# A change to a kernel

A Trainium2 kernel in raw Bass. Each change is traced through the code before it is run; then its result is given, and at the end why.

## The inputs

From the reference program:

~~~python
D_MODEL = 1024
BATCH = 1
SEQ = 512
DEPTH = 2
CHUNK = 64
Q_BLOCK = 128
EPS = 1e-6
GDN_WIDTH = D_MODEL // 2
GDN_HEAD_DIM = 128
GDN_HEADS = GDN_WIDTH // GDN_HEAD_DIM
CONV_K = 4
FOX_WIDTH = D_MODEL - GDN_WIDTH
FOX_HEAD_DIM = 64
FOX_HEADS = FOX_WIDTH // FOX_HEAD_DIM
MEM_TOKENS = 256
MEM_HEADS = 4
MEM_HEAD_DIM = D_MODEL // MEM_HEADS
PEER_HEADS = 8
PEER_KEYS = 128
PEER_EXPERTS = PEER_KEYS * PEER_KEYS
PEER_QDIM = 256
PEER_HALF = PEER_QDIM // 2
PEER_TOPK = 16
PEER_TOKEN_BLOCK = 128
IN_COLS = 3 * GDN_WIDTH + GDN_WIDTH + 2 * GDN_HEADS + 3 * FOX_WIDTH + FOX_HEADS
kernel_name = "hybrid_gdn_fox_peer_trunk"
_drawn_inputs = setup_inputs
def setup_inputs(seed: int = 0) -> dict:
    key = jax.random.key(seed)
    ks = jax.random.split(key, 26)
    nrm = jax.random.normal
    D = D_MODEL
    def gain(k, n):
        return 1.0 + 0.02 * nrm(k, (DEPTH, n), jnp.float32)
    dt = jnp.exp(jax.random.uniform(ks[5], (DEPTH, GDN_HEADS), jnp.float32,
                                    minval=np.log(1e-3), maxval=np.log(1e-1)))
    return {
        "x": nrm(ks[0], (BATCH, SEQ, D), jnp.float32),
        "mem": nrm(ks[1], (BATCH, MEM_TOKENS, D), jnp.float32),
        "mix_norm": gain(ks[2], D),
        "w_in": nrm(ks[3], (DEPTH, D, IN_COLS), jnp.float32) * D ** -0.5,
        "conv_w": nrm(ks[4], (DEPTH, CONV_K, 1, 3 * GDN_WIDTH), jnp.float32) * CONV_K ** -0.5,
        "a_log": jnp.log(jax.random.uniform(ks[6], (DEPTH, GDN_HEADS), jnp.float32, minval=1.0, maxval=16.0)),
        "dt_bias": dt + jnp.log(-jnp.expm1(-dt)),
        "gdn_out_norm": gain(ks[7], GDN_HEAD_DIM),
        "fox_q_norm": gain(ks[8], FOX_HEAD_DIM),
        "fox_k_norm": gain(ks[9], FOX_HEAD_DIM),
        "fox_f_bias": 2.0 + 0.5 * nrm(ks[10], (DEPTH, FOX_HEADS), jnp.float32),
        "w_out": nrm(ks[11], (DEPTH, D, D), jnp.float32) * D ** -0.5,
        "xattn_norm": gain(ks[12], D),
        "mem_norm": gain(ks[13], D),
        "w_mq": nrm(ks[14], (DEPTH, D, D), jnp.float32) * D ** -0.5,
        "w_mkv": nrm(ks[15], (DEPTH, D, 2 * D), jnp.float32) * D ** -0.5,
        "mq_norm": gain(ks[16], MEM_HEAD_DIM),
        "mk_norm": gain(ks[17], MEM_HEAD_DIM),
        "w_mo": nrm(ks[18], (DEPTH, D, D), jnp.float32) * D ** -0.5,
        "ffn_norm": gain(ks[19], D),
        "w_pq": nrm(ks[20], (DEPTH, D, PEER_HEADS * PEER_QDIM), jnp.float32) * D ** -0.5,
        "sub_keys": nrm(ks[21], (DEPTH, 2, PEER_HEADS, PEER_KEYS, PEER_HALF), jnp.float32) * PEER_HALF ** -0.5,
        "expert_u": nrm(ks[22], (DEPTH, PEER_EXPERTS, D), jnp.float32) * D ** -0.5,
        "expert_v": nrm(ks[23], (DEPTH, PEER_EXPERTS, D), jnp.float32) * PEER_HEADS ** -0.5,
    }
def setup_inputs(seed=0):
    import zlib
    import numpy as np
    out = dict(_drawn_inputs(seed))
    spreads = {}
    factors = {'xattn_norm': 3.627, 'mem_norm': 3.042, 'mq_norm': 3.55, 'mk_norm': 3.547}
    for name, (base, spread) in spreads.items():
        noise = np.random.default_rng([zlib.crc32(name.encode()), seed]).standard_normal(out[name].shape)
        drawn = base * np.exp(spread * noise) if base else spread * noise
        out[name] = __import__('jax').numpy.asarray(drawn.astype(out[name].dtype))
    for name, factor in factors.items():
        out[name] = (out[name] * factor).astype(out[name].dtype)
    return out
~~~

## The kernel

This version passes the check below. Parts that the changes do not touch are left out, as marked.

~~~python
import concourse.bass as bass
import numpy as np
from concourse import mybir
from contextlib import ExitStack
P = 128
D = 1024
SEQ = 512
DEPTH = 2
NT = SEQ // P
DC = D // P
CH = 64
GH = 4
# ... lines 13 to 17 left out
PH = 8
TOPK = 16
CONV_K = 4
NEXP_HI = 128
EPS = 1e-6
N_PAIRS = 11
# ... lines 24 to 41 stand in the diff
_at = 0
for _name, _n in (("mix", DC), ("xattn", DC), ("mem", DC), ("ffn", DC), ("conv", 12 * CONV_K), ("gdn_out", 1),
# ... lines 44 to 51 left out
CC = {}
# ... lines 53 to 61 left out
    same = (a // CH) == (b // CH)
# ... lines 63 to 82 left out
    return c
def trunk_kernel(nc, x, mem, weights, params, consts, keys, expert_u, expert_v, out):
# ... lines 85 to 91 stand in the diff
    ctx = ExitStack()
    with ctx:
        def sb(name, shape, dt=f32):
            return ctx.enter_context(nc.sbuf_tensor(name, shape, dt))
        def sem(name):
            return ctx.enter_context(nc.semaphore(name))
        X = sb("X", [P, NT, D])
# ... lines 99 to 107 left out
        PS = ctx.enter_context(nc.psum_tensor("PS", [P, 8, 512], f32))
        ident = cst[:, CC["ident"]:CC["ident"] + P]
# ... lines 110 to 114 left out
        iota = cst[:, CC["iota"]:CC["iota"] + P]
# ... lines 116 to 128 left out
        def area(name, offset, *dims, dt=f32):
            n = int(np.prod(dims))
            assert offset + n <= ARENA, (name, offset, dims)
            return nc.alloc_sbuf_tensor_at(name, [P, *dims], dt, offset=base + 4 * offset)[:]
        def area_r(name, offset, *dims):
            return area(name, offset, *dims, dt=f32r)
        def along(v, n):
            a = v.shape[1]
            return v.rearrange("p (a o) -> p a o", o=1).to_broadcast([P, a, n])
        def over(v, n):
            b = v.shape[1]
            return v.rearrange("p (o b) -> p o b", o=1).to_broadcast([P, n, b])
# ... lines 141 to 199 left out
        mem_hi, mem_lo = area_r("mem_hi", 16384, DC, MEM), area_r("mem_lo", 2048, DC, MEM)
# ... lines 201 to 203 left out
        xtmp = area("xtmp", 12288, 8, 512)
        h_hi, h_lo = area_r("h_hi", 0, DC, SEQ), area_r("h_lo", 4096, DC, SEQ)
# ... lines 206 to 221 stand in the diff
        v_hi, v_lo = area_r("v_hi", 0, QUAD, D), area_r("v_lo", 4096, QUAD, D)
        g_hi, g_lo = area_r("g_hi", 8192, QUAD, NG * P), area_r("g_lo", 9728, QUAD, NG * P)
# ... lines 224 to 230 stand in the diff
        top = sb("top", [P, 16, TOPK])
        topi = sb("topi", [P, 16, TOPK], u32)
# ... lines 233 to 239 stand in the diff
        own_place, layer_rows = places[:, 0:1], places[:, 1:2]
        act_index = area("act_index", 24320, N_SLOTS, dt=u32)
        place_f = area("place_f", 24448, N_SLOTS)
        x_loaded, const_loaded, out_stored = [sem(f"x_loaded{t}") for t in range(NT)], sem("const_loaded"), sem("out_stored")
        par_loaded, mem_loaded, keys_loaded = sem("par_loaded"), sem("mem_loaded"), sem("keys_loaded")
        w_loaded = [sem("w_loaded0"), sem("w_loaded1")]
        w_free = [sem("w_free0"), sem("w_free1")]
        layer_left, cleared, layer_entered = sem("layer_left"), sem("cleared"), sem("layer_entered")
        local = []
        def lsem(name):
            s = sem(name)
            local.append(s)
            return s
        stage_done = lsem("stage_done")
# ... lines 254 to 274 left out
        crow_saved, crow_loaded = lsem("crow_saved"), lsem("crow_loaded")
        fqk_hi_ready = lsem("fqk_hi_ready")
# ... lines 277 to 294 stand in the diff
        uhi_ready, ulo_ready, vhi_ready, vlo_ready = lsem("uhi_ready"), lsem("ulo_ready"), lsem("vhi_ready"), lsem("vlo_ready")
        act_done, gelu_done, wt_ready, whi_ready, wlo_ready = (lsem("act_done"), lsem("gelu_done"), lsem("wt_ready"),
# ... lines 297 to 299 left out
        (S_NORM1, S_PROJ, S_KQ, S_INV, S_SCAN, S_ONORM, S_FOX, S_OUT1, S_NORM2, S_XPROJ, S_XNORM,
         S_XATT, S_OUT2, S_NORM3, S_PQ, S_PICK, S_PEER) = range(17)
        def stage_end(eng, l, k):
            eng.drain().then_inc(stage_done, 1)
            eng.wait_ge(stage_done, 4 * (k + 1))
        def layer_end(eng, l):
            eng.sem_inc(layer_left, 1)
# ... lines 307 to 311 left out
        def _(sp):
# ... lines 313 to 316 left out
            with nc.sync.Fori(0, DEPTH) as l:
                w_layer = weights[bass.ds(l, 1)].rearrange("l q s p n -> (l q) s p n")
                for p in range(MIX_GROUPS):
# ... lines 320 to 325 left out
                    else:
                        sp.dma_start(wring[:, s].rearrange("p c n -> p (c n)"), w_layer[(p - 1) // 2, (p - 1) % 2]).then_inc(w_loaded[s], 16)
                with nc.sync.Fori(MIX_GROUPS // 2, N_PAIRS) as q:
                    for s in range(2):
                        sp.wait_ge(w_free[s], l * N_PAIRS + q + 1)
                        sp.dma_start(wring[:, s].rearrange("p c n -> p (c n)"),
                                     w_layer[bass.ds(q, 1), s].rearrange("q p n -> (q p) n")).then_inc(w_loaded[s], 16)
                u_layer = expert_u[bass.ds(l, 1)].rearrange("l i p n -> (l i) p n")
                v_layer = expert_v[bass.ds(l, 1)].rearrange("l (i p) n -> p (l i) n", p=P)
# ... lines 335 to 360 stand in the diff
                def load_pair(g, ks):
                    for k in ks:
                        half, r = k // QUAD, k % QUAD
                        if r == 0:
                            sp.wait_ge(wt_ready, g * PAIR + (k + 4))
                            load_gated(g * 2 + half, half)
                        sp.wait_ge(vhi_ready, g * PAIR + (k + 1))
                        sp.wait_ge(vlo_ready, g * PAIR + (k + 1))
# ... lines 369 to 377 left out
        def _(pe):
            mm = nc.tensor.matmul
# ... lines 380 to 389 left out
            def parts_product(bank_ap, a_hi, a_lo, b_hi, b_lo, first, final):
                mm(bank_ap, a_hi, b_hi, start=first, stop=False)
                mm(bank_ap, a_hi, b_lo, start=False, stop=False)
                return mm(bank_ap, a_lo, b_hi, start=False, stop=final)
# ... lines 394 to 425 left out
            def row_sums(base, lhsTs, squares):
                for i, lhsT in enumerate(lhsTs):
                    pe.wait_ge(sq_ready, base + i + 1)
                    mm(PS[0:NROW, 0, :], lhsT, squares[:, (base + i) % 2, :], start=i == 0, stop=i == len(lhsTs) - 1).then_inc(ss_done, 1)
            def spread_rows(base, rs_count, heads_of, rows, n=SEQ):
                pe.wait_ge(rs_ready, rs_count)
                for i, lhsTs in enumerate(heads_of):
# ... lines 433 to 436 left out
                    for half, lhsT in enumerate(lhsTs):
                        last = mm(PS[half * part:(half + 1) * part, 2 + i % 4, 0:n], lhsT, rows[:, 0:n], start=True, stop=True)
# ... lines 439 to 446 stand in the diff
                stage_end(pe, l, S_NORM1)
                def small_product(c, m):
                    return parts_product(PS[0:16, 7, :], w_hi[:, c % WCHUNKS, 0:16], w_lo[:, c % WCHUNKS, 0:16],
# ... lines 450 to 470 left out
                def qk_row_sum(i):
# ... lines 472 to 474 left out
                    at = i if i < 8 else 8 + 2 * (i - 8)
# ... lines 476 to 760 left out
                for t in range(NT):
                    if t >= 2:
                        pe.wait_ge(sc_stored, t - 1)
                    for k in range(16):
                        last = mm(PS[:, 4 * (t % 2) + k // 4, (k % 4) * P:(k % 4 + 1) * P], qp[:, k, t * P:(t + 1) * P], keys_sb[:, k, :],
                                  start=True, stop=True)
# ... lines 767 to 807 stand in the diff
                    pe.wait_ge(vhi_ready, g * PAIR + (k + 1 + QUAD))
                    pe.wait_ge(whi_ready, g * PAIR + (k + 1))
                    pe.wait_ge(vlo_ready, g * PAIR + (k + 1 + QUAD))
                    pe.wait_ge(wlo_ready, g * PAIR + (k + 3))
                    for i in range(2 * NG):
                        t, half = i // 2, i % 2
                        ts, hs = slice(t * P, (t + 1) * P), slice(half * 512, (half + 1) * 512)
# ... lines 815 to 830 left out
        def _(act):
# ... lines 832 to 863 left out
            for t in range(NT):
                act.wait_ge(x_loaded[t], 16)
                squares(t, X[:, t:t + 1], 1)
# ... lines 867 to 876 stand in the diff
                    split_w(l, p // 2, p % 2, LATE)
                def split_early(p):
                    split_w(l, p // 2, p % 2, EARLY)
                def raw_store(p):
                    for i in range(4 * (p - 1), 4 * p):
                        act.wait_ge(proj_done, i + 1)
                        fn(raw[:, i, 3:RW], PS[:, i % 8, :], ACT.Copy).then_inc(raw_stored, 1)
# ... lines 884 to 967 left out
                for t in range(NT):
                    act.dma_start(gb[:, :, t * P:(t + 1) * P],
                                  grow_dram[t * GH:(t + 1) * GH, :].rearrange("(o h) n -> o h n", o=1).to_broadcast([P, GH, P])).then_inc(gb_loaded, 16)
                stage_end(act, l, S_PROJ)
                act.wait_ge(gb_loaded, 16 * NT)
                fn(glast[:, :, :], gb[:, :, CH - 1:SEQ:CH], ACT.Exp)
                for t in range(NT):
                    act.wait_ge(diff_ready, t + 1)
                    fn(tmp[:, 0, :], tmp[:, 0, :], ACT.Exp, bias=zero_col, scale=-1.0)
                    fn(tmp[:, 1, :], tmp[:, 1, :], ACT.Exp)
                    act.drain().then_inc(decay_ready, 1)
                for h in range(GH):
# ... lines 980 to 985 stand in the diff
                    if k >= 6:
                        act.wait_ge(inv_done, k - 1)
                    fn(tmp[:, 2 + k % 2, :], PS[:, k % 2, :], ACT.Copy).then_inc(p_stored, 1)
                stage_end(act, l, S_INV)
                def uw_store(t):
# ... lines 991 to 993 left out
                    fn(u_tok[:, t, 0:2 * P].rearrange("p (h n) -> p h n", n=P), pair[:, :, 1, :], ACT.Copy).then_inc(uw_by_act, 1)
                def state_half(n):
                    act.wait_ge(state_done[0], n)
                    fn(tmp[:, n, 0:2 * P], PS[:, 2 * ((n - 1) % 2), 0:2 * P], ACT.Copy).then_inc(state_by_act, 1)
# ... lines 998 to 1044 left out
                stage_end(act, l, S_FOX)
                split_first(l, PAIR_OUT, x_hi, yT)
# ... lines 1047 to 1052 stand in the diff
                rstd(NT, NT + MT).then_inc(rstd_ready, NT + MT)
                stage_end(act, l, S_NORM2)
                split_first(l, PAIR_MQ, x_hi, hT)
                for i in range(DC // 2):
                    fn(mem_hi[:, 2 * i:2 * i + 2, :], memT[:, 2 * i:2 * i + 2, :], ACT.Copy).then_inc(x_hi_ready, 1)
                group_banks = [range(4), range(4, 8), range(8, 12), range(12, 16), range(16, 18), range(18, 20)]
                for g, banks in enumerate(group_banks):
# ... lines 1060 to 1107 left out
                split_first(l, PAIR_PQ, h_hi, hT)
                for g in range(4):
                    split_w(l, PAIR_PQ + g // 2, g % 2, LATE)
                    if g < 3:
                        split_w(l, PAIR_PQ + (g + 1) // 2, (g + 1) % 2, EARLY)
# ... lines 1113 to 1188 stand in the diff
                        act.wait_ge(v_loaded[k % QUAD], g * 32 + 16 * (k // QUAD) + 16)
                        act.wait_ge(tile_used, g * PAIR + (k + 1))
                        fn(v_hi[:, k % QUAD, :], v_raw[:, k % QUAD, :], ACT.Copy).then_inc(vhi_ready, 1)
                    def split_gated(k):
                        act.wait_ge(wt_ready, g * PAIR + (k + 9))
                        act.wait_ge(tile_used, g * PAIR + (k + 1))
                        fn(g_hi[:, k % QUAD, :], wt_ring[:, k % 2, :], ACT.Copy).then_inc(whi_ready, 1)
# ... lines 1196 to 1203 left out
        def _(dve):
# ... lines 1205 to 1238 left out
            def split_x(x0, dst, src, hi, step=1):
                for i in range(DC // step):
                    cs = slice(i * step, (i + 1) * step)
                    dve.wait_ge(x_hi_ready, x0 + i + 1)
                    v.tensor_tensor(dst[:, cs, :], src[:, cs, :], hi[:, cs, :].bitcast(f32), ALU.subtract).then_inc(x_lo_ready, 1)
# ... lines 1244 to 1247 left out
            v.tensor_reduce(own_place, gate0[:], AX.X, ALU.add)
# ... lines 1249 to 1251 left out
            with nc.vector.Fori(0, DEPTH) as l:
                dve.wait_ge(par_loaded, l * 16 + 16)
# ... lines 1254 to 1259 stand in the diff
                def convolve(m):
                    dve.wait_ge(raw_stored, m + 9)
# ... lines 1262 to 1269 left out
                def make_selectors():
# ... lines 1271 to 1275 left out
                    for shift in (0, LOW_ROW):
                        at = NROW2 - 1 + shift
# ... lines 1278 to 1313 left out
                def square_low(i):
# ... lines 1315 to 1324 left out
                    v.tensor_tensor(sq_lo[:, i % 2, :], sq_f[:, i % 2, :], sq_hi[:, i % 2, :].bitcast(f32), ALU.subtract).then_inc(sq_ready, 1)
                def apply_qk(i, rs):
                    x_i = qk_items[i]
                    if i < 8:
                        v.tensor_tensor(x_i, x_i, rs, ALU.mult).then_inc(normed, 1)
# ... lines 1330 to 1335 stand in the diff
                for m in range(4):
                    convolve(m)
# ... lines 1338 to 1517 left out
                add_residual(8)
                stage_end(dve, l, S_OUT2)
# ... lines 1520 to 1525 stand in the diff
                    dve.drain()
                    v.match_replace(scratch, best_v[:, 0:8], values, NEG)
                    v.max_index(best_i[:, 0:8], best_v[:, 0:8], values)
                    dve.drain()
# ... lines 1530 to 1538 stand in the diff
                        v.tensor_tensor(cand.rearrange("p (a b) -> p a b", b=TOPK), along(top[:, 2 * h, :], TOPK),
# ... lines 1540 to 1591 stand in the diff
                v.tensor_scalar(place_f[:], place_f[:], layer_rows, float(SEQ), ALU.subtract, ALU.mult)
                dve.drain()
                v.tensor_scalar(act_index[:], place_f[:], own_place, None, ALU.add)
                dve.drain().then_inc(index_ready, 1)
                with v.Fori(0, NEXP_HI // PAIR) as g:
                    def gated_acts(k):
                        half, r = k // QUAD, k % QUAD
                        if r == 0:
                            dve.wait_ge(gate_loaded[half], g * 16 + 16)
# ... lines 1601 to 1612 stand in the diff
                    def low_values(k):
                        dve.wait_ge(vhi_ready, g * PAIR + (k + 1 + QUAD))
                        v.tensor_tensor(v_lo[:, k % QUAD, :], v_raw[:, k % QUAD, :], v_hi[:, k % QUAD, :].bitcast(f32), ALU.subtract).then_inc(vlo_ready, 1)
                    def gathered_value(k):
                        r = k % GATHERS
                        dve.drain()
                        dve.wait_ge(row_gathered[r], l * (16 * N_SLOTS // GATHERS) + g * (16 * PAIR // GATHERS) + 16 * (k // GATHERS + 1))
                        v.scalar_tensor_tensor(X[:, 0, :], v_rows[r][:], w0[:, bass.ds(g * PAIR + k, 1)], X[:, 0, :],
                                               ALU.mult, ALU.add).then_inc(macs_done, 1)
                    def gathered_weights(half):
                        slots = bass.ds(g * PAIR + half * PAIR // 2, PAIR // 2)
                        dve.wait_ge(act_gathered[half], l * (16 * N_SLOTS // 2) + g * (16 * PAIR // 2) + 16 * PAIR // 2)
# ... lines 1625 to 1632 left out
                for i in range(2 * NG):
                    t, half = i // 2 + 1, i % 2
# ... lines 1635 to 1641 left out
        def _(pool):
            g = nc.gpsimd
            pool.wait_ge(const_loaded, 16)
            def split_w(q, s, cols=512):
                for c in range(DC):
                    pool.wait_ge(w_hi_ready, q * (2 * DC) + (s * DC + c + 1))
                    g.tensor_tensor(w_lo[:, c % WCHUNKS, 0:cols], wring[:, s, c, 0:cols], w_hi[:, c % WCHUNKS, 0:cols].bitcast(f32),
                                    ALU.subtract).then_inc(w_lo_ready, 1)
                pool.drain().then_inc(w_free[s], 1)
# ... lines 1651 to 1657 stand in the diff
                split_w(0, 1)
                with g.Fori(1, MIX_GROUPS // 2) as q:
# ... lines 1660 to 1678 left out
                for k in range(4 * LEVELS):
# ... lines 1680 to 1685 left out
                    g.tensor_tensor(tmp[:, k % 2, :].rearrange("p (h n) -> p h n", n=P),
                                    A[:, t, :].rearrange("p (h n) -> p h n", n=P), over(level(k // 4), GH), ALU.mult).then_inc(lev_ready, 1)
# ... lines 1688 to 1691 left out
                for k, pairs in ((S_OUT1, [PAIR_OUT]), (S_NORM2, []), (S_XPROJ, [PAIR_MQ, PAIR_MK, PAIR_MV]), (S_XNORM, []), (S_XATT, []),
                                 (S_OUT2, [PAIR_MO]), (S_NORM3, [])):
                    for q in pairs:
# ... lines 1695 to 1697 left out
                pool.dma_start(keys_sb.rearrange("p k n -> p (k n)"), keys[bass.ds(l, 1)].rearrange("l p n -> (l p) n")).then_inc(keys_loaded, 16)
# ... lines 1699 to 1713 stand in the diff
                        g.indirect_dma_start(act0[:, k:k + 1], None, acts_by_place,
                                             bass.IndirectOffsetOnAxis(act_index[:, k:k + 1], 0)).then_inc(act_gathered[half_group % 2], 16)
                def gather_row(k):
                    if k >= GATHERS:
                        pool.wait_ge(macs_done, k - GATHERS + 1)
                    g.indirect_dma_start(v_rows[k % GATHERS][:], None, value_rows,
                                         bass.IndirectOffsetOnAxis(row_index[:, k:k + 1], 0)).then_inc(row_gathered[k % GATHERS], 16)
                value_rows = expert_v.rearrange("l e d -> (l e) d")
                acts_by_place = acts_dram.rearrange("i p (n o) -> (i p n) o", o=1)
                for slot in range(2):
                    pool.wait_ge(act_saved[slot], 16 * NEXP_HI // 2)
# ... lines 1725 to 1778 left out
~~~

## The check

Each version is built for the chip and then run in the instruction-level simulator with its race detector on. The run must end, and the outputs must be finite and agree with the reference within bounds. A version can fail by a data race, a semaphore race, a deadlock, NaN or inf, wrong values, a read of memory that it has not written, or a refusal by the build. The simulator fills memory that was never written with NaN and refuses most reads of bytes that still belong to an earlier tile.

## Change 1, to the kernel above

~~~diff
--- before.py
+++ after.py
@@ -24,18 +24,15 @@
 PAIR_VS, PAIR_OUT, PAIR_MQ, PAIR_MK, PAIR_MV, PAIR_MO, PAIR_PQ = 3, 4, 5, 6, 7, 8, 9
 WCHUNKS = 4
 NEG = -1e30
-HOT = 4
-HOTS = P // HOT
-GATE_CHUNKS = 4
-U_SPREAD = 16
-U_PICK = 20
-U_FIRST = NEXP_HI - (NT - 1) * (U_PICK + U_SPREAD)
+U_RING = 4
+LOWS_TO_BEST, LOWS_OF_DENSE, LOWS_OF_GATHERED = 9, 30, 15
+PICK_ORDER = (1, 2, 3, 0)
+SCATTERS = 8
 NG = NT - 1
 GATHERS = 4
 MIX_GROUPS = 8
 N_QK = 16
 N_SLOTS = P
-HOTS_PER_U = HOTS // U_SPREAD
 QUAD = 4
 PAIR = 2 * QUAD
 PC = {}
@@ -85,7 +82,7 @@
     f32, u32 = mybir.dt.float32, mybir.dt.uint32
     ALU, ACT, AX = mybir.AluOpType, mybir.ActivationFunctionType, mybir.AxisListType
     f32r = mybir.dt.float32r
-    gates_dram = nc.dram_tensor("gates_dram", (NG - 1, P, NEXP_HI, P), f32, kind="Internal").ap()
+    gates_dram = nc.dram_tensor("gates_dram", (NG, P, NEXP_HI, P), f32, kind="Internal").ap()
     crow_dram = nc.dram_tensor("crow_dram", (NT * FH, P), f32, kind="Internal").ap()
     grow_dram = nc.dram_tensor("grow_dram", (NT * GH, P), f32, kind="Internal").ap()
     acts_dram = nc.dram_tensor("acts_dram", (NEXP_HI, P, SEQ), f32, kind="Internal").ap()
@@ -206,16 +203,22 @@
         qp = area("qp", 28744, 16, SEQ)
         keys_sb = area("keys_sb", 16384, 16, P)
         scores = area("scores", 18432, NT, 16 * P)
-        hot_own = area("hot", 8192, 2, 2, HOT * P)
-        def hot(t, s):
-            return hot_own[:, s] if s < 2 else scores[:, t, (s - 2) * 2 * HOT * P:(s - 1) * 2 * HOT * P].rearrange("p (k n) -> p k n", k=2)
-        u_raw = area("u_raw", 10240, 2, DC * P)
-        u_hi, u_lo = area_r("u_hi", 12288, 2, DC * P), area_r("u_lo", 14336, 2, DC * P)
+        u_raw_0, u_hi_0, u_lo_0 = area("u_raw", 10240, 2, DC * P), area_r("u_hi", 12288, 2, DC * P), area_r("u_lo", 14336, 2, DC * P)
+        u_raw_2, u_hi_2, u_lo_2 = area("u_raw2", 26624, 2, DC * P), area_r("u_hi2", 28672, 2, DC * P), area_r("u_lo2", 30720, 2, DC * P)
+        def ring_of(first, second, slot):
+            return first[:, slot] if slot < 2 else second[:, slot - 2]
+        def u_raw(slot):
+            return ring_of(u_raw_0, u_raw_2, slot)
+        def u_hi(slot):
+            return ring_of(u_hi_0, u_hi_2, slot)
+        def u_lo(slot):
+            return ring_of(u_lo_0, u_lo_2, slot)
         act_ring = area("act_ring", 16384, 2, SEQ)
         picked = area("picked", 17408, 3, P)
         digitf = area("digitf", 17792, 2, P)
         digits = area("digits", 18048, 2, P, dt=u32)
-        gstage = area("gstage", 26624, NEXP_HI, P)
+        gate_place, gate_value = area("gate_place", 32768, NG, P, dt=u32), area("gate_value", 33152, NG, P)
+        zeros = area("zeros", 32384, 2 * P)
         rest = area("rest", 43008, 4, P)
         cand = area("cand", 43520, 2 * P)
         cand2 = area("cand2", 43776, 2 * P)
@@ -224,7 +227,7 @@
         wt_ring = area("wt_ring", 11264, 2, NG * P)
         v_raw = area("v_raw", 18432, QUAD, D)
         saved_ring = [area("saved0", 22528, QUAD, NG * P), area("saved1", 12032, QUAD, NG * P)]
-        gate_ring = [area("gates0", 43008, NG - 1, QUAD * P), area("gates1", 13568, NG - 1, QUAD * P)]
+        gate_ring = [area("gates0", 43008, NG, QUAD * P), area("gates1", 33600, NG, QUAD * P)]
         v_rows = [area(f"v_row{r}", at, D) for r, at in enumerate((14592, 15616, 16640, 24576))]
         act0 = area("act0", 24064, N_SLOTS)
         w0 = area("w0", 24192, N_SLOTS)
@@ -233,7 +236,6 @@
         topf = sb("topf", [P, 16, TOPK])
         best = sb("best", [P, PH, TOPK])
         besti = sb("besti", [P, PH, TOPK], u32)
-        pickT = sb("pickT", [P, 3, P])
         gate0 = sb("gate0", [P, N_SLOTS])
         row_index = sb("row_index", [P, N_SLOTS], u32)
         places = sb("places", [P, 2])
@@ -277,18 +279,17 @@
         gemm_done = lsem("gemm_done")
         xg_done, xg_stored = lsem("xg_done"), lsem("xg_stored")
         sc_done, sc_stored = lsem("sc_done"), lsem("sc_stored")
-        gate_diff, gate_exp, picks_ready, pickT_done, pickT_stored = (lsem("gate_diff"), lsem("gate_exp"), lsem("picks_ready"),
-                                                                      lsem("pickT_done"), lsem("pickT_stored"))
+        gate_diff, gate_exp, picks_ready = lsem("gate_diff"), lsem("gate_exp"), lsem("picks_ready")
+        zeros_ready, gates_zeroed, scatter_room = lsem("zeros_ready"), lsem("gates_zeroed"), lsem("scatter_room")
         x_hi_ready, x_lo_ready = lsem("x_hi_ready"), lsem("x_lo_ready")
         w_hi_ready, w_lo_ready, w_used = lsem("w_hi_ready"), lsem("w_lo_ready"), lsem("w_used")
-        hot_ready, spread_done, spread_stored = lsem("hot_ready"), lsem("spread_done"), lsem("spread_stored")
+        gates_scattered = [sem("gates_scattered0"), sem("gates_scattered1")]
         bc_done = lsem("bc_done")
         index_ready, macs_done = lsem("index_ready"), lsem("macs_done")
         act_gathered = [sem("act_gathered0"), sem("act_gathered1")]
         row_gathered = [sem(f"row_gathered{r}") for r in range(GATHERS)]
-        gates_out = lsem("gates_out")
         act_saved = [lsem("act_saved0"), lsem("act_saved1")]
-        u_loaded = [lsem("u_loaded0"), lsem("u_loaded1")]
+        u_loaded = [lsem(f"u_loaded{r}") for r in range(U_RING)]
         v_loaded = [lsem(f"v_loaded{r}") for r in range(QUAD)]
         gate_loaded = [lsem("gate_loaded0"), lsem("gate_loaded1")]
         saved_loaded = [lsem("saved_loaded0"), lsem("saved_loaded1")]
@@ -335,26 +336,31 @@
                 def load_u(n, slot):
                     sp.wait_ge(uhi_ready, n + 1)
                     sp.wait_ge(ulo_ready, n + 1)
-                    sp.dma_start(u_raw[:, slot], u_layer[bass.ds(n, 1)].rearrange("i p n -> (i p) n")).then_inc(u_loaded[slot], 16)
+                    sp.dma_start(u_raw(slot), u_layer[bass.ds(n, 1)].rearrange("i p n -> (i p) n")).then_inc(u_loaded[slot], 16)
                 sp.wait_ge(stage_done, 4 * (S_NORM3 + 1))
                 sp.dma_start(par[:], params[DEPTH - 1]).then_inc(par_loaded, 16)
-                with nc.sync.Fori(0, NEXP_HI // 2) as j:
-                    for slot in range(2):
-                        load_u(j * 2 + slot, slot)
+                for slot in range(2):
+                    load_u(slot, slot)
+                sp.wait_ge(stage_done, 4 * (S_PQ + 1))
+                for slot in range(2, U_RING):
+                    load_u(slot, slot)
+                with nc.sync.Fori(1, NEXP_HI // U_RING) as j:
+                    for slot in range(U_RING):
+                        load_u(j * U_RING + slot, slot)
                 gates_by_row = gates_dram.rearrange("t p i c -> p t (i c)")
                 def load_gated(quad, half):
                     sp.dma_start(gate_ring[half], gates_by_row[:, :, bass.ds(quad * (QUAD * P), QUAD * P)]).then_inc(gate_loaded[half], 16)
                     sp.dma_start(saved_ring[half], acts_dram[bass.ds(quad * QUAD, QUAD), :, P:SEQ].rearrange("i p n -> p i n")).then_inc(saved_loaded[half], 16)
                 def load_v(n, r):
                     sp.dma_start(v_raw[:, r], v_layer[:, bass.ds(n, 1), :].rearrange("p o n -> p (o n)")).then_inc(v_loaded[r], 16)
-                sp.wait_ge(picks_ready, NG)
-                sp.wait_ge(spread_done, 4 + (NG - 1) * HOTS)
-                sp.wait_ge(gates_out, 16 * GATE_CHUNKS * (NG - 1))
+                sp.wait_ge(index_ready, 1)
+                for r in range(QUAD):
+                    load_v(r, r)
                 for slot in range(2):
                     sp.wait_ge(act_saved[slot], 16 * QUAD // 2)
+                for half in range(2):
+                    sp.wait_ge(gates_scattered[half], l * (8 * NG * P) + 8 * NG * P)
                 load_gated(0, 0)
-                for r in range(QUAD):
-                    load_v(r, r)
                 sp.wait_ge(stage_done, 4 * (S_PICK + 1))
                 for slot in range(2):
                     sp.wait_ge(act_saved[slot], 16 * NEXP_HI // 2)
@@ -439,8 +445,7 @@
                     last.then_inc(bc_done, 1)
             pe.wait_ge(const_loaded, 16)
             with nc.tensor.Fori(0, DEPTH) as l:
-                pe.sem_inc(act_done, 2)
-                pe.sem_inc(spread_done, 4)
+                pe.sem_inc(act_done, U_RING)
                 pe.sem_inc(w_used, WCHUNKS)
                 pe.sem_inc(tile_used, QUAD)
                 norm_transposes(0, NT)
@@ -767,41 +772,18 @@
                     last.then_inc(sc_done, 1)
                 pe.drain().then_inc(stage_done, 1)
                 def expert_acts(n, slot):
-                    pe.wait_ge(uhi_ready, n + 3)
-                    pe.wait_ge(ulo_ready, n + 3)
+                    pe.wait_ge(uhi_ready, n + (U_RING + 1))
+                    pe.wait_ge(ulo_ready, n + (U_RING + 1))
                     pe.wait_ge(gelu_done, n + 1)
                     for c in range(DC):
                         cs = slice(c * P, (c + 1) * P)
-                        last = parts_product(PS[:, slot, :], u_hi[:, slot, cs], u_lo[:, slot, cs], h_hi[:, c, :], h_lo[:, c, :],
+                        last = parts_product(PS[:, slot, :], u_hi(slot)[:, cs], u_lo(slot)[:, cs], h_hi[:, c, :], h_lo[:, c, :],
                                              c == 0, c == DC - 1)
                     last.then_inc(act_done, 1)
                 pe.wait_ge(sc_stored, NT - 1)
-                with nc.tensor.Fori(0, U_FIRST // 2) as j:
-                    for slot in range(2):
-                        expert_acts(j * 2 + slot, slot)
-                for t in range(NG):
-                    u0 = U_FIRST + t * (U_PICK + U_SPREAD)
-                    with nc.tensor.Fori(0, U_PICK // 2 - 1) as j:
-                        for slot in range(2):
-                            expert_acts(j * 2 + (u0 + slot), slot)
-                    expert_acts(u0 + U_PICK - 2, 0)
-                    pe.wait_ge(picks_ready, t + 1)
-                    for k in range(3):
-                        last = nc.tensor.transpose(PS[:, 4, k * P:(k + 1) * P], picked[:, k, :], ident)
-                    last.then_inc(pickT_done, 1)
-                    expert_acts(u0 + U_PICK - 1, 1)
-                    with nc.tensor.Fori(0, U_SPREAD // 2) as j:
-                        for slot in range(2):
-                            expert_acts(j * 2 + (u0 + U_PICK + slot), slot)
-                            for m in range(HOTS_PER_U):
-                                ring = slot * HOTS_PER_U + m
-                                step = j * (2 * HOTS_PER_U) + (t * HOTS + ring)
-                                pe.wait_ge(hot_ready, step + 1)
-                                pe.wait_ge(spread_stored, step + 1)
-                                for e in range(HOT):
-                                    es = slice(e * P, (e + 1) * P)
-                                    last = mm(PS[:, 5 + ring % 2, es], hot(t + 1, ring % 4)[:, 1, es], hot(t + 1, ring % 4)[:, 0, es], start=True, stop=True)
-                                last.then_inc(spread_done, 1)
+                with nc.tensor.Fori(0, NEXP_HI // U_RING) as j:
+                    for slot in range(U_RING):
+                        expert_acts(j * U_RING + slot, slot)
                 stage_end(pe, l, S_PICK)
                 def expert_values(g, k, first, final):
                     r = k % QUAD
@@ -867,10 +849,9 @@
             rstd(0, NT)
             with nc.scalar.Fori(0, DEPTH) as l:
                 act.sem_inc(raw_stored, 8)
-                act.sem_inc(gelu_done, 2)
-                act.sem_inc(uhi_ready, 2)
+                act.sem_inc(gelu_done, U_RING)
+                act.sem_inc(uhi_ready, U_RING)
                 act.sem_inc(vhi_ready, QUAD)
-                act.sem_inc(spread_stored, 2)
                 act.drain().then_inc(rstd_ready, NT)
                 stage_end(act, l, S_NORM1)
                 def split_late(p):
@@ -980,6 +961,10 @@
                     if h >= 2:
                         act.wait_ge(qd_ready, h - 1)
                     fn(tmp[:, 6 + h % 2, :], gb[:, h, :], ACT.Exp).then_inc(eg_ready, 1)
+                act.wait_ge(zeros_ready, 1)
+                for t in range(NG):
+                    act.dma_start(gates_dram[t].rearrange("p i c -> p (i c)").rearrange("p (r n) -> p r n", n=2 * P),
+                                  zeros.rearrange("p (o n) -> p o n", o=1).to_broadcast([P, NEXP_HI // 2, 2 * P])).then_inc(gates_zeroed, 16)
                 stage_end(act, l, S_KQ)
                 for k in range(4, 4 * LEVELS):
                     act.wait_ge(p_done, k - 3)
@@ -1047,6 +1032,7 @@
                 split_w(l, PAIR_OUT, 0, LATE)
                 split_w(l, PAIR_OUT, 1, range(DC))
                 stage_end(act, l, S_OUT1)
+                act.wait_ge(gates_zeroed, 16 * NG)
                 squares(NT, X, NT)
                 act.wait_ge(mem_loaded, l * 16 + 16)
                 squares(2 * NT, memx, MT)
@@ -1113,76 +1099,44 @@
                     for b in range(4 * g, 4 * g + 4):
                         act.wait_ge(xg_done, 20 + b + 1)
                         fn(qp[:, b, :], PS[:, b % 8, :], ACT.Copy).then_inc(xg_stored, 1)
-                def split_u(n, half_n, slot):
-                    act.wait_ge(u_loaded[slot], half_n * 16 + 16)
+                def split_u(n, round_n, slot):
+                    act.wait_ge(u_loaded[slot], round_n * 16 + 16)
                     act.wait_ge(act_done, n + 1)
-                    fn(u_hi[:, slot, :], u_raw[:, slot, :], ACT.Copy).then_inc(uhi_ready, 1)
-                def gelu(n, slot):
-                    act.wait_ge(act_done, n + 3)
-                    fn(act_ring[:, slot, :], PS[:, slot, :], ACT.Gelu_apprx_tanh).then_inc(gelu_done, 1)
+                    fn(u_hi(slot), u_raw(slot), ACT.Copy).then_inc(uhi_ready, 1)
                 def gelu_saved(n, half_n, slot, first=False):
                     if not first:
-                        act.wait_ge(act_saved[slot], half_n * 16)
-                    gelu(n, slot)
-                    act.wait_ge(gelu_done, n + 3)
-                    act.dma_start(acts_dram[bass.ds(n, 1)].rearrange("i p n -> (i p) n"), act_ring[:, slot]).then_inc(act_saved[slot], 16)
-                def acts_step(j, slot, first=False, final=False):
-                    if not final:
-                        split_u(j * 2 + (slot + 2), j + 1, slot)
-                    gelu_saved(j * 2 + slot, j, slot, first)
-                def gates_store(t, i):
-                    n = NEXP_HI // GATE_CHUNKS
-                    act.dma_start(gates_dram[t, :, bass.ds(i * n, n), :].rearrange("j i t -> j (i t)"),
-                                  gstage[:, bass.ds(i * n, n), :].rearrange("j i t -> j (i t)")).then_inc(gates_out, 16)
+                        act.wait_ge(act_saved[slot % 2], half_n * 16)
+                    act.wait_ge(act_done, n + (U_RING + 1))
+                    fn(act_ring[:, slot % 2, :], PS[:, slot, :], ACT.Gelu_apprx_tanh).then_inc(gelu_done, 1)
+                    act.wait_ge(gelu_done, n + (U_RING + 1))
+                    act.dma_start(acts_dram[bass.ds(n, 1)].rearrange("i p n -> (i p) n"), act_ring[:, slot % 2]).then_inc(act_saved[slot % 2], 16)
+                def acts_round(j, first=False, final=False):
+                    for slot in range(U_RING):
+                        if not final:
+                            split_u(j * U_RING + (slot + U_RING), j + 1, slot)
+                        gelu_saved(j * U_RING + slot, j * 2 + slot // 2, slot, first and slot < 2)
+                def gate_exps(i):
+                    act.wait_ge(gate_diff, i + 1)
+                    fn(picked[:, 2, :], picked[:, 2, :], ACT.Exp).then_inc(gate_exp, 1)
                 split_u(0, 0, 0)
                 split_u(1, 0, 1)
                 for t in range(NT):
                     act.wait_ge(sc_done, t + 1)
                     fn(scores[:, t, :], PS[:, 4 * (t % 2):4 * (t % 2) + 4, :].rearrange("p b n -> p (b n)"), ACT.Copy).then_inc(sc_stored, 1)
                 stage_end(act, l, S_PQ)
-                for slot in range(2):
-                    acts_step(0, slot, first=True)
-                with nc.scalar.Fori(1, U_FIRST // 2 - 1) as j:
-                    for slot in range(2):
-                        acts_step(j, slot)
-                act.wait_ge(gate_diff, 1)
-                fn(picked[:, 2, :], picked[:, 2, :], ACT.Exp).then_inc(gate_exp, 1)
-                for slot in range(2):
-                    acts_step(U_FIRST // 2 - 1, slot)
-                for t in range(NG):
-                    j0 = (U_FIRST + t * (U_PICK + U_SPREAD)) // 2
-                    pairs = U_PICK // 2
-                    if t:
-                        with nc.scalar.Fori(0, GATE_CHUNKS) as j:
-                            gates_store(t - 1, j)
-                            for slot in range(2):
-                                acts_step(j + j0, slot)
-                    with nc.scalar.Fori(GATE_CHUNKS if t else 0, pairs - 1) as j:
-                        for slot in range(2):
-                            acts_step(j + j0, slot)
-                    act.wait_ge(gate_diff, t + 2)
-                    fn(picked[:, 2, :], picked[:, 2, :], ACT.Exp).then_inc(gate_exp, 1)
-                    acts_step(pairs - 1 + j0, 0)
-                    act.wait_ge(pickT_done, t + 1)
-                    fn(pickT[:, 0:3, :].rearrange("p k n -> p (k n)"), PS[:, 4, 0:3 * P], ACT.Copy).then_inc(pickT_stored, 1)
-                    acts_step(pairs - 1 + j0, 1)
-                    if t:
-                        act.wait_ge(gates_out, 16 * GATE_CHUNKS * t)
-                    def spread_pair(j, final=False):
-                        for slot in range(2):
-                            acts_step(j + (j0 + pairs), slot, final=final)
-                            for m in range(HOTS_PER_U):
-                                ring = slot * HOTS_PER_U + m
-                                step = j * (2 * HOTS_PER_U) + ring
-                                act.wait_ge(spread_done, step + (t * HOTS + 5))
-                                fn(gstage[:, :, bass.ds(step * HOT, HOT)],
-                                   PS[:, 5 + ring % 2, :].rearrange("p (e i) -> p i e", i=P), ACT.Copy).then_inc(spread_stored, 1)
-                    last_pair = t == NG - 1
-                    with nc.scalar.Fori(0, U_SPREAD // 2 - last_pair) as j:
-                        spread_pair(j)
-                    if last_pair:
-                        spread_pair(U_SPREAD // 2 - 1, final=True)
-                    act.wait_ge(spread_stored, 2 + (t + 1) * HOTS)
+                for slot in range(2, U_RING):
+                    split_u(slot, 0, slot)
+                rounds = [(2 + i * LOWS_OF_DENSE + LOWS_TO_BEST + U_RING - 1) // U_RING for i in range(NT)]
+                acts_round(0, first=True)
+                at = 1
+                for i in range(NT):
+                    with nc.scalar.Fori(at, rounds[i]) as j:
+                        acts_round(j)
+                    gate_exps(i)
+                    at = rounds[i]
+                with nc.scalar.Fori(at, NEXP_HI // U_RING - 1) as j:
+                    acts_round(j)
+                acts_round(NEXP_HI // U_RING - 1, final=True)
                 stage_end(act, l, S_PICK)
                 with nc.scalar.Fori(0, NEXP_HI // PAIR) as g:
                     def split_v(k):
@@ -1254,6 +1208,7 @@
                 dve.sem_inc(wt_ready, PAIR)
                 dve.sem_inc(vlo_ready, QUAD)
                 dve.sem_inc(wlo_ready, 2)
+                dve.sem_inc(ulo_ready, U_RING)
                 norm(0, X, NT, "mix", hT)
                 stage_end(dve, l, S_NORM1)
                 split_x(XP_MIX, x_lo, hT, x_hi)
@@ -1330,6 +1285,8 @@
                     else:
                         v.scalar_tensor_tensor(x_i, x_i, pcol("fox_q" if i < 12 else "fox_k"), rs, ALU.mult, ALU.mult).then_inc(normed, 1)
                 qk_items = [conv[:, i, :] for i in range(8)] + [raw[:, 16 + i, 3:RW] for i in range(8)]
+                v.memset(zeros, 0.0)
+                dve.drain().then_inc(zeros_ready, 1)
                 make_selectors()
                 dve.wait_ge(pad_zeroed, 1)
                 soft_arguments()
@@ -1520,6 +1477,12 @@
                 norm(2 * NT + MT, X, NT, "ffn", hT)
                 stage_end(dve, l, S_NORM3)
                 split_x(XP_PQ, h_lo, hT, h_hi)
+                def low_u(n):
+                    dve.wait_ge(uhi_ready, n + (U_RING + 1))
+                    slot = n % U_RING
+                    v.tensor_tensor(u_lo(slot), u_raw(slot), u_hi(slot).bitcast(f32), ALU.subtract).then_inc(ulo_ready, 1)
+                for n in range(2):
+                    low_u(n)
                 stage_end(dve, l, S_PQ)
                 def top16(values, scratch, best_v, best_i):
                     v.max(best_v[:, 0:8], values)
@@ -1530,9 +1493,14 @@
                     v.max(best_v[:, 8:16], scratch)
                     dve.drain()
                     v.max_index(best_i[:, 8:16], best_v[:, 8:16], scratch)
-                for t in range(NT):
+                n_low = 2
+                for i, t in enumerate(PICK_ORDER):
+                    start = n_low
                     for k in range(16):
                         top16(scores[:, t, k * P:(k + 1) * P], rest[:, k % 4, :], top[:, k, :], topi[:, k, :])
+                        if k % 3 == 2:
+                            low_u(n_low)
+                            n_low += 1
                     dve.drain()
                     v.tensor_copy(topf[:], topi[:])
                     for h in range(PH):
@@ -1540,52 +1508,73 @@
                                         over(top[:, 2 * h + 1, :], TOPK), ALU.add)
                         dve.drain()
                         top16(cand, cand2, best[:, h, :], besti[:, h, :])
+                        if h % 2 == 1:
+                            low_u(n_low)
+                            n_low += 1
+                    assert n_low == start + LOWS_TO_BEST
                     dve.drain()
                     flat = besti[:].rearrange("p h k -> p (h k)")
                     v.tensor_scalar(digits[:, 0, :], flat, 4, None, ALU.logical_shift_right)
                     v.tensor_scalar(digits[:, 1, :], flat, 15, None, ALU.bitwise_and)
-                    if t >= 2:
-                        dve.wait_ge(pickT_done, t - 1)
                     v.tensor_tensor(picked[:, 2, :].rearrange("p (h k) -> p h k", k=TOPK), best[:],
                                     best[:, :, 0:1].to_broadcast([P, PH, TOPK]), ALU.subtract)
                     dve.drain().then_inc(gate_diff, 1)
                     v.tensor_copy(digitf[:], digits[:])
                     dve.drain()
+                    low_u(n_low)
+                    n_low += 1
+                    side_hot = scores[:, t, :].rearrange("p (k a) -> p k a", a=TOPK)
                     for side in range(2):
-                        side_hot = scores[:, t, :].rearrange("p (k a) -> p k a", a=TOPK)
                         v.tensor_tensor(side_hot, along(digitf[:, side, :], TOPK), over(iota[:, 0:TOPK], P), ALU.is_equal)
                         dve.drain()
                         for h in range(PH):
                             v.tensor_tensor(side_hot[:, h * TOPK:(h + 1) * TOPK, :], side_hot[:, h * TOPK:(h + 1) * TOPK, :],
                                             over(topf[:, 2 * h + side, :], TOPK), ALU.mult)
                         dve.drain()
+                        low_u(n_low)
                         v.tensor_reduce(picked[:, side, :], side_hot, AX.X, ALU.add)
                         dve.drain()
-                    dve.wait_ge(gate_exp, t + 1)
+                        low_u(n_low + 1)
+                        n_low += 2
+                    dve.wait_ge(gate_exp, i + 1)
                     gate = picked[:, 2, :].rearrange("p (h k) -> p h k", k=TOPK)
                     v.tensor_reduce(rsum[:, 0:PH], gate, AX.X, ALU.add)
                     dve.drain()
                     v.reciprocal(rinv[:, 0:PH], rsum[:, 0:PH])
                     dve.drain()
+                    low_u(n_low)
+                    n_low += 1
                     if t == 0:
                         v.tensor_tensor(gate0.rearrange("p (h k) -> p h k", k=TOPK), gate, along(rinv[:, 0:PH], TOPK), ALU.mult)
                         v.scalar_tensor_tensor(digitf[:, 0, :], picked[:, 0, :], float(P), picked[:, 1, :], ALU.mult, ALU.add)
                         dve.drain()
                         v.tensor_scalar(row_index[:], digitf[:, 0, :], layer_rows, None, ALU.add)
                         dve.drain().then_inc(index_ready, 1)
+                        assert n_low == start + LOWS_OF_GATHERED
                         continue
                     v.tensor_tensor(gate, gate, along(rinv[:, 0:PH], TOPK), ALU.mult)
-                    dve.drain().then_inc(picks_ready, 1)
-                    dve.wait_ge(pickT_stored, t)
-                    with v.Fori(0, HOTS // 4) as j:
-                        for k in range(4):
-                            dve.wait_ge(spread_done, j * 4 + ((t - 1) * HOTS + k + 1))
-                            for e in range(HOT):
-                                es = slice(e * P, (e + 1) * P)
-                                hi_key, lo_key, gate_col = (pickT[:, r, bass.ds(j * (4 * HOT) + k * HOT + e, 1)] for r in range(3))
-                                v.tensor_scalar(hot(t, k)[:, 0, es], iota, hi_key, gate_col, ALU.is_equal, ALU.mult)
-                                last = v.tensor_scalar(hot(t, k)[:, 1, es], iota, lo_key, None, ALU.is_equal)
-                            last.then_inc(hot_ready, 1)
+                    v.tensor_scalar(digitf[:, 0, :], picked[:, 0, :], float(P), own_place, ALU.mult, ALU.add)
+                    dve.drain()
+                    v.scalar_tensor_tensor(digitf[:, 0, :], picked[:, 1, :], float(NEXP_HI * P), digitf[:, 0, :], ALU.mult, ALU.add)
+                    dve.drain()
+                    v.tensor_scalar(gate_place[:, t - 1, :], digitf[:, 0, :], float((t - 1) * P * NEXP_HI * P), None, ALU.add)
+                    same_place = scores[:, t, :].rearrange("p (k n) -> p k n", n=P)
+                    for h in range(PH):
+                        slots = slice(h * TOPK, (h + 1) * TOPK)
+                        v.tensor_tensor(same_place, along(digitf[:, 0, slots], P), over(digitf[:, 0, :], TOPK), ALU.is_equal)
+                        dve.drain()
+                        v.tensor_tensor(same_place, same_place, over(picked[:, 2, :], TOPK), ALU.mult)
+                        dve.drain()
+                        low_u(n_low)
+                        n_low += 1
+                        v.tensor_reduce(gate_value[:, t - 1, slots], same_place, AX.X, ALU.add)
+                        dve.drain().then_inc(picks_ready, 1)
+                        if h < PH - 1:
+                            low_u(n_low)
+                            n_low += 1
+                    assert n_low == start + LOWS_OF_DENSE
+                for n in range(n_low, NEXP_HI):
+                    low_u(n)
                 stage_end(dve, l, S_PICK)
                 v.tensor_copy(place_f[:], row_index[:])
                 dve.drain()
@@ -1601,12 +1590,8 @@
                             dve.wait_ge(saved_loaded[half], g * 16 + 16)
                         dve.wait_ge(wlo_ready, g * PAIR + (k + 1))
                         wt, saved = wt_ring[:, k % 2, :], saved_ring[half][:, r, :]
-                        last = (NG - 1) * P
-                        v.tensor_tensor(wt[:, 0:last].rearrange("p (t c) -> p t c", c=P),
-                                        saved[:, 0:last].rearrange("p (t c) -> p t c", c=P),
-                                        gate_ring[half][:, :, r * P:(r + 1) * P], ALU.mult)
-                        v.tensor_tensor(wt[:, last:NG * P], saved[:, last:NG * P],
-                                        gstage[:, bass.ds(g * PAIR + k, 1), :].rearrange("p o c -> p (o c)"), ALU.mult).then_inc(wt_ready, 1)
+                        v.tensor_tensor(wt.rearrange("p (t c) -> p t c", c=P), saved.rearrange("p (t c) -> p t c", c=P),
+                                        gate_ring[half][:, :, r * P:(r + 1) * P], ALU.mult).then_inc(wt_ready, 1)
                     def low_part(k):
                         dve.wait_ge(whi_ready, g * PAIR + (k + 1))
                         v.tensor_tensor(g_lo[:, k % QUAD, :], wt_ring[:, k % 2, :], g_hi[:, k % QUAD, :].bitcast(f32), ALU.subtract).then_inc(wlo_ready, 1)
@@ -1651,7 +1636,6 @@
             for s in range(2):
                 pool.sem_inc(w_free[s], 1)
             with g.Fori(0, DEPTH) as l:
-                pool.sem_inc(ulo_ready, 2)
                 stage_end(pool, l, S_NORM1)
                 g.memset(raw[:, 0:12, 0:CONV_K - 1], 0.0).then_inc(pad_zeroed, 1)
                 split_w(0, 0, cols=16)
@@ -1699,15 +1683,19 @@
                 for q in (PAIR_PQ, PAIR_PQ + 1):
                     for s in range(2):
                         split_w(q, s)
-                def split_u(n, slot):
-                    pool.wait_ge(uhi_ready, n + 3)
-                    g.tensor_tensor(u_lo[:, slot, :], u_raw[:, slot, :], u_hi[:, slot, :].bitcast(f32), ALU.subtract).then_inc(ulo_ready, 1)
-                for slot in range(2):
-                    split_u(slot, slot)
                 stage_end(pool, l, S_PQ)
-                with g.Fori(1, NEXP_HI // 2) as j:
-                    for slot in range(2):
-                        split_u(j * 2 + slot, slot)
+                gates_by_place = gates_dram.rearrange("t p i (c o) -> (t p i c) o", o=1)
+                for t in range(NG):
+                    for h in range(PH):
+                        pool.wait_ge(picks_ready, t * PH + h + 1)
+                        for k in range(h * TOPK, (h + 1) * TOPK):
+                            issued = t * P + k
+                            group = issued // SCATTERS
+                            if group >= 2 and issued % SCATTERS == 0:
+                                pool.wait_ge(gates_scattered[group % 2], l * (8 * NG * P) + 16 * SCATTERS * (group // 2))
+                                pool.sem_inc(scatter_room, 1)
+                            g.indirect_dma_start(gates_by_place, bass.IndirectOffsetOnAxis(gate_place[:, t, k:k + 1], 0),
+                                                 gate_value[:, t, k:k + 1], None).then_inc(gates_scattered[group % 2], 16)
                 stage_end(pool, l, S_PICK)
                 def gather_acts(half_group):
                     for k in range(half_group * (PAIR // 2), (half_group + 1) * (PAIR // 2)):
~~~

### Trace

1. Hunks in order.
 - Constants: U_RING=4, LOWS counts, PICK_ORDER, SCATTERS=8.
 - gates_dram becomes (3,128,128,128).
 - Arena: `hot` and `gstage` go. u_raw2, u_hi2, u_lo2, gate_place, gate_value and zeros arrive, and the gate rings widen to 3 tiles.
 - pickT is removed.
 - Semaphores: six go; zeros_ready, gates_zeroed, scatter_room, two gates_scattered and two more u_loaded arrive.
 - SP: four-slot load_u, new waits before load_v and load_gated.
 - PE: presets of 4, banks 0-3, no transposes or spreads.
 - ACT: zeroing DMAs in S_KQ, acts_round, gate_exps.
 - DVE: zeros memset, low_u, gate places and summed values, one multiply in gated_acts.
 - Pool: split_u replaced by 384 scatters per layer.

2. Arena, in words. u_raw2 is 26624-28672, u_hi2 28672-30720, u_lo2 30720-32768, gate_place 32768-33152, gate_value 33152-33536, gates1 33600-35136. All lie inside the old gstage span 26624-43008, which was live through S_PEER. qp is 28744-36936, so u_hi2 and u_lo2 overlap it. PE reads qp for the scores, then does `pe.drain().then_inc(stage_done, 1)`. `split_u(2)` follows ACT's S_PQ stage_end, low_u(2) follows DVE's, and load_u(2) waits `4 * (S_PQ + 1)`. Closed.

3. gates0 is 43008-44544. It overlaps rest, cand and cand2 (up to 44032) and runs 512 words beyond. SP waits `index_ready` 1, which DVE raises after t=0, the last of (1,2,3,0), behind a drain; only low_u follows in S_PICK. saved0 (22528-24064) and v_raw (18432-22528) lie over scores and have the same guard. The value of ARENA and any tenant of 44032-44544 are in left-out lines.

4. zeros is 32384-32640, inside u_lo2. DVE writes it in S_PROJ and drains into zeros_ready. ACT waits 1, issues three DMAs, and waits `16 * NG` = 48 before squares in S_NORM2. u_lo2 is written only in S_PICK. The other S_PROJ to S_OUT1 tenants are left out. Shapes: 64 x 256 = 16384 = 128 x 128, so every word of gates_dram is written; 128 x 64 runs over 16 engines is 512 each, far below 65,535.

5. U ring.
 - load_u(n) waits uhi and ulo at n+1. With preset 4 that means split and low of n-4 have finished; n=0 passes on the presets.
 - split_u(n) waits act_done n+1, so PE has finished n-4. low_u(n) waits uhi n+5, so it inherits that.
 - PE waits n+5 for both halves and gelu_done n+1 for its bank.
 - Scores used banks 0-3 for t=0 and t=2. `sc_stored` 3 covers t=2, while t=3 is in banks 4-7.
 - The last n is 127: split_u(127) comes in round 30, and round 31 is final.

6. act_ring still has two slots. For n=4j+slot the wait is 16(2j+slot//2). For n=2 it is 16, for n=4 it is 32, for n=127 it is 16*63. Each equals all prior saves on that semaphore, so no later DMA can fill an earlier count.

7. Can DVE and ACT block each other? rounds = 3, 11, 18, 26. k%3==2 gives five lows and odd h gives four, so 9. The next low and four in the sides make 14 before the gate_exp wait, and one more makes 15. A dense tile adds 8+7, so 30. The asserts hold.
 - i=0: gate_diff rises after low 10. Rounds 0-2 need lows to 11 and supply splits to 15. DVE issues low 11 after gate_diff and waits gate_exp after low 15. Both are met.
 - i=1: start 32. ACT needs lows to 43 and supplies splits to 47; DVE reaches 45 before waiting.
 - i=2: start 62. ACT needs 71 and supplies 75; DVE reaches 75, exactly.
 - i=3: start 92. ACT needs 103 and supplies 107; DVE reaches 105.
 The rest runs to 127 against Fori(26,31) and the final round. No cycle.

8. S_PQ: low_u(0) and low_u(1) come after split_x, so h_lo is already issued when DVE waits for ACT's split_u. PE's qp products need nothing later from DVE. No deadlock.

9. Gate places. acts use expert*512 + own_place, so own_place is the token's partition. The place is lo*16384 + hi*128 + p + (t-1)*2097152, matching gates_dram [t, p, i, c] with p=lo, i=hi. The maximum is 6291455, below 2^24, so fp32 is exact. Drains stand between dependent steps. gate_place is written before the drain carrying the first picks_ready.

10. Duplicates: a token may pick one expert in two heads. `is_equal` over 128 slots times the gates, reduced, gives every duplicate the full sum, so whichever write lands last is right. The [P,16,128] view fills the 2048 words of scores[:, t]. Within one DMA the places differ in p, so indices are unique as the Trainium skill's DMA page requires. Across two DMAs of neighbouring heads equal places can be in flight together, up to 16 issues. The values are identical plain writes, so the result stands. Whether the detector resolves indirect addresses and objects to equal bytes is not settled by the printed lines; this stays a possible data race.

11. Scatter counts. 384/8 = 48 groups, 24 per parity, 24*8*16 = 3072 = 8*NG*P. Group 2 waits 128, group 47 waits 128*23; both mean every DMA issued so far on that semaphore. SP waits l*3072+3072 on both before load_gated. picks_ready waits run 1 to 24 in t-1 order 0,1,2, matching PICK_ORDER. scatter_room is raised only by Pool and nothing waits on it. Zeroing lands before S_NORM2 ends, well before any scatter.

12. S_PEER: gate_ring is [P,3,512] and its slice [P,3,128], matching wt and saved viewed as (t c). load_gated(0,0) needs acts 0-3; each act_saved at 32 gives them, since the third save on that semaphore waits for 32. gates1 no longer overlaps u_lo.

13. Weighing. Ring, stage and scatter counts all agree, and no certain fault appears. The riskiest new access is the run of overlapping scatters into gates_dram, whose value is closed by the summed `gate_value`; the unseen tenants of zeros and the end of the arena come next. The forecast is a pass, with a data race the leading alternative.

Verdict before the run: it passes the check (chance of passing: 69 in 100).

### Result

The version failed with a data race.

~~~text
RaceCondition: Single-core race (core 0)
WRITE(gates_dram) without proper synchronization with prior op WRITE(gates_dram) that updates gates_scattered1 to 496, but this WRITE only waited on gates_scattered1 >= 384. Both are SDMA packets (numbered per (queue, engine) ring, over the whole run, in the order their producers registered them): prior is packet #64 on SWDGE queue 0 (qPoolDynamic) engine 14; current is packet #71 on SWDGE queue 0 (qPoolDynamic) engine 14: same ring (engine 14), but no packet from #64 up to (not including) #71 carries DMB or WB, and a bit on the later packet itself orders nothing before it. Remedy: DMB or WB o [cut]
Prior Instruction I-10406 :  PL DMACopy out=[dt.float32@gates_dram_set:[[1, 6291456], [1, 1]]] in=[dt.float32@gate_value_106_set+62:[[384, 128], [1, 1]], dt.uint32@gate_place_105_set+62:[[384, 128], [1, 1]], R[Pool_last_index_10404]] queue=qPoolDynamic mode=Copy oob_is_err=True cce_op=AluOpType.bypass single_packet=False ant_dge_precooked=False  update:S[gates_scattered1]+=16
Current Instruction I-10432 :  PL DMACopy out=[dt.float32@gates_dram_set:[[1, 6291456], [1, 1]]] in=[dt.float32@gate_value_106_set+69:[[384, 128], [1, 1]], dt.uint32@gate_place_105_set+69:[[384, 128], [1, 1]], R[Pool_last_index_10430]] queue=qPoolDynamic mode=Copy oob_is_err=True cce_op=AluOpType.bypass single_packet=False ant_dge_precooked=False  update:S[gates_scattered0]+=16
~~~

## Trying a fix

Step 10 names this fault. In the message, which is cut inside its remedy, column 62 (head 3) brings `gates_scattered1` to 496; column 69 (head 4) holds only the 384 waited for in group 7. Each head must wait for all earlier heads on both semaphores.

~~~diff
--- before.py
+++ after.py
@@ -1692,6 +1692,7 @@
                             issued = t * P + k
                             group = issued // SCATTERS
-                            if group >= 2 and issued % SCATTERS == 0:
-                                pool.wait_ge(gates_scattered[group % 2], l * (8 * NG * P) + 16 * SCATTERS * (group // 2))
+                            if issued and issued % TOPK == 0:
+                                for half in range(2):
+                                    pool.wait_ge(gates_scattered[half], l * (8 * NG * P) + 16 * SCATTERS * (group // 2))
                                 pool.sem_inc(scatter_room, 1)
                             g.indirect_dma_start(gates_by_place, bass.IndirectOffsetOnAxis(gate_place[:, t, k:k + 1], 0),
~~~

One head's 16 experts are distinct, so equal places occur only across heads, and a head now starts when every earlier write has landed. Before head 4 both counts must reach 512, which covers 496; each semaphore gains 128 per head, so the waits are exact and reachable. At most 16 scatters stay in flight, as before, and the final 3072 is unchanged. What remains is a later fault that the race hid, in layer 1 or in S_PEER. Chance of passing: 85 in 100.

The patched version passed the check.

The run confirms that ordering the heads removes the race and that no later fault was hidden; the patched version was not run on a chip. It cures the fault by ordering the writes. It gives up the overlap of one head's last scatters with the next head's first. "Each head must wait for all earlier heads" is too wide: places carry `(t - 1)`, so waits between tiles order nothing that collides.

## Why change 1 failed

Two DMA writes of one address must be ordered by the earlier one's completion, for example by a wait that counts it; otherwise the check counts them as a race whatever bytes they carry. The Trainium skill's DMA page agrees that one queue does not order writes. The message gives all of `gates_dram` as each output and prints no colliding address. That the two columns share a place follows from the pass: the 16 scatters of one head still run with no wait between them, and a check that took each scatter as a write of the whole tensor would refuse them. Before the change the gates of the first two dense tiles reached `gates_dram` through `gates_store`, in separate chunks, and those of the last stayed in `gstage`. On a chip, duplicates are plain writes of one sum, so either order should leave the same word.

The trace in hindsight. Step 10 reached the pair: "equal places can be in flight together, up to 16 issues". It then excused it with "The values are identical plain writes", and left open whether the detector objects. The check lists a data race as a failure of its own, beside wrong values, so equal bytes do not clear two unordered writes.

Step 11 proved only that each wait covers "every DMA issued so far on that semaphore", and never asked about the other one. Step 13 turned agreeing counts into a pass.

Step 2 is incomplete: qp (28744-36936) also covers gate_place, gate_value and gates1, and zeros from step 4. For the first three the S_PQ barrier that it quotes closes the overlap; zeros is finished with by the `gates_zeroed` wait before S_NORM2 ends.

To carry over. When a change scatters by computed index with several DMAs in flight, find which DMAs can name the same address and check that a wait covers the completion of every earlier one of them, on each alternating semaphore. Equal values can save the result on the chip but not the race check.
